# A change to a kernel

A Trainium2 kernel in Tile. Each change is traced through the code before it is run; then its result is given, and at the end why.

## The inputs

From the reference program:

~~~python
D_MODEL = 1024
BATCH = 1
SEQ = 512
DEPTH = 2
N_MIXERS = 3
MEM_LEN = 256
DA_HEADS = 8
DA_HEAD_DIM = 64
DA_QBLOCK = 128
ROPE_THETA = 10000.0
POOL_WINDOWS = (2, 4, 8, 16)
POOL_GROUPS = len(POOL_WINDOWS)
POOL_GROUP_DIM = D_MODEL // POOL_GROUPS
RET_HEADS = 4
RET_QK_DIM = D_MODEL // RET_HEADS
RET_V_DIM = 2 * RET_QK_DIM
RET_CHUNK = 128
XA_HEADS = 4
XA_HEAD_DIM = D_MODEL // XA_HEADS
D_FF = 2816
DEEPNORM_ALPHA = (2 * DEPTH) ** 0.25
DEEPNORM_BETA = (8 * DEPTH) ** -0.25
LN_EPS = 1e-5
N_DA = len(range(0, DEPTH, N_MIXERS))
N_POOL = len(range(1, DEPTH, N_MIXERS))
N_RET = len(range(2, DEPTH, N_MIXERS))
kernel_name = "hybrid_diffattn_pool_retention_deepnorm"
_drawn_inputs = setup_inputs
def setup_inputs(seed: int = 0) -> dict:
    key = jax.random.key(seed)
    ks = jax.random.split(key, 24)
    f32 = jnp.float32
    D, F = D_MODEL, D_FF
    nrm = lambda k, shape, std: jax.random.normal(k, shape, f32) * std
    x = nrm(ks[0], (BATCH, SEQ, D), 1.0)
    mem = nrm(ks[1], (BATCH, MEM_LEN, D), 1.0)
    offset = jax.random.randint(ks[2], (BATCH, 1), 0, 4096, dtype=jnp.int32)
    positions = (jnp.arange(SEQ, dtype=jnp.int32)[None, :] + offset).astype(jnp.int32)
    ffn_w_in = nrm(ks[3], (DEPTH, 2, D, 2 * F), D ** -0.5)
    ffn_w_out = nrm(ks[4], (DEPTH, 2, F, D), F ** -0.5 * DEEPNORM_BETA)
    ln_g = 1.0 + nrm(ks[5], (DEPTH, 4, D), 0.02)
    ln_b = nrm(ks[6], (DEPTH, 4, D), 0.02)
    da_w_qkv = nrm(ks[7], (N_DA, D, 3 * DA_HEADS * 2 * DA_HEAD_DIM), D ** -0.5)
    da_w_o = nrm(ks[8], (N_DA, DA_HEADS * 2 * DA_HEAD_DIM, D),
                 (DA_HEADS * 2 * DA_HEAD_DIM) ** -0.5 * DEEPNORM_BETA)
    da_lam_q = nrm(ks[9], (N_DA, 2, DA_HEAD_DIM), 0.1)
    da_lam_k = nrm(ks[10], (N_DA, 2, DA_HEAD_DIM), 0.1)
    da_subln_g = 1.0 + nrm(ks[11], (N_DA, 2 * DA_HEAD_DIM), 0.02)
    pool_w = nrm(ks[12], (N_POOL, POOL_GROUPS, POOL_GROUP_DIM, POOL_GROUP_DIM),
                 POOL_GROUP_DIM ** -0.5 * DEEPNORM_BETA)
    pool_b = nrm(ks[13], (N_POOL, POOL_GROUPS, POOL_GROUP_DIM), 0.02)
    pool_scale = 1.0 + nrm(ks[14], (N_POOL, D), 0.02)
    ret_w_qkvg = nrm(ks[15], (N_RET, D, 2 * RET_HEADS * RET_QK_DIM + 2 * RET_HEADS * RET_V_DIM),
                     D ** -0.5)
    ret_w_o = nrm(ks[16], (N_RET, RET_HEADS * RET_V_DIM, D),
                  (RET_HEADS * RET_V_DIM) ** -0.5 * DEEPNORM_BETA)
    xa_wq = nrm(ks[17], (DEPTH, D, D), D ** -0.5)
    xa_wkv = nrm(ks[18], (DEPTH, D, 2 * D), D ** -0.5)
    xa_wo = nrm(ks[19], (DEPTH, D, D), D ** -0.5 * DEEPNORM_BETA)
    return {"x": x, "mem": mem, "positions": positions,
            "ffn_w_in": ffn_w_in, "ffn_w_out": ffn_w_out, "ln_g": ln_g, "ln_b": ln_b,
            "da_w_qkv": da_w_qkv, "da_w_o": da_w_o, "da_lam_q": da_lam_q,
            "da_lam_k": da_lam_k, "da_subln_g": da_subln_g,
            "pool_w": pool_w, "pool_b": pool_b, "pool_scale": pool_scale,
            "ret_w_qkvg": ret_w_qkvg, "ret_w_o": ret_w_o,
            "xa_wq": xa_wq, "xa_wkv": xa_wkv, "xa_wo": xa_wo}
def setup_inputs(seed=0):
    import zlib
    import numpy as np
    out = dict(_drawn_inputs(seed))
    spreads = {}
    factors = {'da_lam_q': 8.0, 'da_subln_g': 23.537, 'pool_b': 4.029, 'pool_scale': 25.197}
    for name, (base, spread) in spreads.items():
        noise = np.random.default_rng([zlib.crc32(name.encode()), seed]).standard_normal(out[name].shape)
        drawn = base * np.exp(spread * noise) if base else spread * noise
        out[name] = __import__('jax').numpy.asarray(drawn.astype(out[name].dtype))
    for name, factor in factors.items():
        out[name] = (out[name] * factor).astype(out[name].dtype)
    return out
~~~

## The kernel

This version passes the check below. Parts that the changes do not touch are left out, as marked.

~~~python
import math
from contextlib import ExitStack, contextmanager, nullcontext
import numpy as np
import concourse.bass as bass
import concourse.tile as tile
from concourse import mybir
F32 = mybir.dt.float32
F32R = mybir.dt.float32r
I32 = mybir.dt.int32
AF = mybir.ActivationFunctionType
ALU = mybir.AluOpType
AX = mybir.AxisListType
PSUM = bass.MemoryType.PSUM
P = 128
D = 1024
S = 512
NT = S // P
KC = D // P
DFF = 2816
FC = DFF // P
DEPTH = 2
MEM = 256
ALPHA = (2 * DEPTH) ** 0.25
EPS = 1e-5
DA_H = 8
DA_DK = 64
XA_H = 4
WINDOWS = (2, 4, 8, 16)
LAM_INIT = 0.8 - 0.6 * math.exp(-0.3 * 0)
NEG = -float(2.0**100)
BAND = P + 16
LEAD, GAP = 6000, 900
MAIN = (
# ... lines 34 to 38 left out
W = dict(
# ... lines 40 to 43 left out
    last=1.0,
)
STEPS = (
# ... lines 47 to 49 left out
SC_ORDER = (0, 1, 2, 3)
HALVES = (slice(0, DA_DK), slice(DA_DK, P))
FFN_TURNS = (((0, 1, 2), ()), ((3, 4), (0, 1)), ((5, 6), (2, 3)), ((7, 8), (4, 5)), ((9, 10), (6, 7)))
FFN_LAST = (8, 9, 10)
GATES = {"xa": (0, 1)}
KEEP = 0
LAST = ((0, 0), (0, 1), (1, 0), (1, 1), (0, 2), (1, 2), (0, 3), (1, 3))
TURNS = ((1, 2), (0, 3))
APART, ROUND, LINE = {"ffn": 64, "da": 448, "pool": 64}, 512, 480
INV_FREQ_BITS = (
# ... lines 60 to 64 left out
def _two_pi_pieces():
    two_pi = 2.0 * math.pi
    pieces, rest = [], two_pi
    for bits in (11, 11, 11):
        e = math.floor(math.log2(abs(rest)))
        unit = 2.0 ** (e - bits + 1)
        c = math.floor(rest / unit) * unit
        pieces.append(c)
        rest -= c
    pieces.append(rest)
    return pieces
# ... lines 76 to 91 left out
WAIT = object()
def drain(units):
    for _ in units:
        pass
def few(units, n):
    for _ in range(n):
        next(units, None)
class Trunk:
    def __init__(self, tc, a, out, upto=8):
        self.tc, self.nc, self.a, self.out, self.upto = tc, tc.nc, a, out, upto
        self.side, self.late, self.gates = [], [], []
        self.ln_next_gb, self.kv_bufs = None, 8
        self.apart = APART["ffn"]
    def warm(self, tile, bank, n):
        for _ in range(n):
            self.nc.tensor.matmul(bank, tile[:, :P], tile[:, P:], start=True, stop=True)
    def split(self, hi, lo, src):
        return (
            self.nc.scalar.copy(hi, src),
            self.nc.vector.tensor_sub(lo, src, hi.bitcast(F32)),
        )
    def split_scaled(self, hi, lo, src, scale):
        self.nc.scalar.activation(hi, src, AF.Copy, scale=scale)
        self.nc.vector.scalar_tensor_tensor(
            lo, src, scale, hi.bitcast(F32), ALU.mult, ALU.subtract
        )
    def act(self, tag, shape=(P, S), dtype=F32R):
        return self.phase[tag].tile(list(shape), dtype, tag=tag, name=tag, bufs=self.bufs[tag])
    def pair(self, tag, shape=(P, S)):
        return self.act(tag, shape), self.act(tag, shape)
    def pool(self, name, **k):
        return self.tc.tile_pool(name=name, bufs=1, reuse_waits="tile", **k)
    def pad(self, ctx, nbytes):
        if nbytes:
            pool = ctx.enter_context(self.pool("pad"))
            pool.tile([P, nbytes // 4], F32, tag="pad", name="pad")
    def to_x(self, ctx):
        self.pad(ctx, ROUND - self.apart)
    def to_w(self, ctx):
        self.pad(ctx, self.apart)
    @contextmanager
    def phase_pool(self, gain, spare, **bufs):
        self.gain, self.spare, self.bufs, self.phase = gain, spare, bufs, {}
        with ExitStack() as ctx:
            for t in bufs:
                if t == "_x":
                    self.to_x(ctx)
                elif t == "_w":
                    self.to_w(ctx)
                else:
                    self.phase[t] = self.stage.get(t) or ctx.enter_context(self.pool(t))
            yield
    @contextmanager
    def stage_pools(self, w, raw, order):
        with ExitStack() as ctx:
            self.stage = {}
            for n in order:
                if n == "wh" == order[0]:
                    self.to_w(ctx)
                if n == "mem":
                    self.to_x(ctx)
                self.stage[n] = ctx.enter_context(self.pool(n))
            self.banks = {n: ctx.enter_context(self.pool(n, space=PSUM)) for n in ("px", "py", "yz")}
            self.w_bufs, self.raw_bufs, self.aux_turn = w, raw, 0
            self.raw_rows = 2 if raw == dict(raw=4) else 4
            yield
    def raw_tile(self, shape, tag="raw"):
        return self.stage[tag].tile([P] + list(shape), F32, tag=tag, name=tag, bufs=self.raw_bufs[tag])
    def mm(self, name):
        return self.mmp.tile([P, S], F32, tag="mm", name=name)
    def aux(self, name, tag=None):
        if tag is None:
            tag = list(self.banks)[self.aux_turn % 3]
            self.aux_turn += 1
        return self.banks[tag].tile([P, S], F32, tag=tag, name=name, bufs=2)
    def small(self, tag, shape=(P, 2)):
        return self.smallp.tile(list(shape), F32, tag=tag, name=tag)
    def tmp(self, tag, shape=(P, S)):
        return self.act(tag, shape, F32)
    def mm3(self, out, w, x, start, stop, again=False):
        mm = self.nc.tensor.matmul
        self.first_mm = mm(out, w[0], x[0], start=start, stop=False, skip_group_check=again)
        mm(out, w[0], x[1], start=False, stop=False, skip_group_check=again)
        self.last_mm = mm(out, w[1], x[0], start=False, stop=stop, skip_group_check=again)
        return 3 * max(107, out.shape[-1] * 0.42)
    def weave(self, main, side, gap, lead=0):
        self.clock, credit, weight = 0, -lead, 1.0
        for ns in main:
            ns = ns or 0
            self.clock += ns
            credit += ns
            while credit >= gap * weight:
                credit -= gap * weight
                weight = next(side, WAIT)
                if weight is WAIT:
                    credit, weight = 0, 1.0
                weight = weight or 1.0
        self.clock = float("inf")
        drain(side)
    def raw(self, shape, src):
        t = self.raw_tile(shape)
        self.nc.sync.dma_start(t, src)
        return t
    def raw_cols(self, w, c0, width=256):
        raw = self.raw_tile((8, 256))
        self.last_load = self.nc.sync.dma_start(
            raw[:, :, :width], w[:, c0 : c0 + width].rearrange("(k p) n -> p k n", p=P)
        )
        return raw
    def split_weights(self, hi, lo, src):
        if not self.gates:
            return self.split(hi, lo, src)
        gate = self.gates.pop(0)
        act, dve = self.turned if gate == NT and not self.late else self.ends[min(gate, NT - 1)]
        with self.tc.issue_after(act.ins):
            self.nc.scalar.copy(hi, src)
        with self.tc.issue_after(dve.ins):
            low = self.nc.vector.tensor_sub(lo, src, hi.bitcast(F32))
        if gate == 1:
            self.queue_behind(self.passes[2], low)
    def hl(self, shape, down=False):
        if "dl" in self.bufs:
            self.slot += 1
            if down or self.by_fours and self.slot % 4 == 0:
                n, near, far = 2 * S, self.apart // 4, (ROUND - self.apart) // 4
                views = []
                for tag, extra, at in (("dh", near, 0 if down else near), ("dl", far, far if down else 0)):
                    t = self.act(tag, (P, n + extra))[:, at : at + n]
                    views.append(t.rearrange("p (a b) -> p a b", a=shape[1]))
                return tuple(views)
        return (
            self.stage["wh"].tile(shape, F32R, tag="wh", name="wh", bufs=self.w_bufs),
            self.stage["wl"].tile(shape, F32R, tag="wl", name="wl", bufs=self.w_bufs),
        )
    def cols(self, raw, j):
        w = self.hl([P, 8, P])
        self.split_weights(w[0], w[1], raw[:, :, j * P : (j + 1) * P])
        return w
    def cols_rope(self, c0, wait=False):
        nc = self.nc
        w = self.hl([P, 8, P])
        raw = self.raw_block(self.a["da_w_qkv"][0][:, c0 : c0 + P].rearrange("(k p) n -> p k n", p=P))
        src = raw.rearrange("p a b -> p (a b)").rearrange("p (c h q e) -> p c q h e", h=2, q=2, e=16)
        hi, lo = (t.rearrange("p k (m q h e) -> p (k m) q h e", m=2, q=2, h=2) for t in w)
        nc.scalar.copy(hi, src)
        with self.tc.issue_after(self.turned[1].ins) if wait else nullcontext():
            for q in range(2):
                self.last_low = nc.vector.tensor_sub(
                    lo[:, :, q], src[:, :, q], hi[:, :, q].bitcast(F32)
                )
        return w
    def wide(self, raw):
        got = []
        for j in range(0, 8, 4):
            t = self.hl([P, 4, 256])
            self.split_weights(t[0], t[1], raw[:, j : j + 4])
            got += [(t[0][:, i], t[1][:, i]) for i in range(4)]
        return got
    def rows(self, w, k0, kn, c0, homes=None):
        got = []
        for k in range(0, kn, self.raw_rows):
# ... lines 253 to 264 left out
            for j in range(0, n, 2):
                t = self.hl([P, 2, S])
                self.split_weights(t[0], t[1], raw[:, j : j + 2])
                got += [(t[0][:, i], t[1][:, i]) for i in range(2)]
        return got
    def xs(self, k, t0=0, t1=S):
        h, j = divmod(k, 4)
        return self.xh[h][:, j, t0:t1], self.xl[h][:, j, t0:t1]
    def project(self, out, w, parts=((0, S),)):
        for t0, t1 in parts:
            for k in range(KC):
                yield self.mm3(
                    out[:, t0:t1],
                    (w[0][:, k], w[1][:, k]),
                    self.xs(k, t0, t1),
                    start=k == 0,
                    stop=k == KC - 1,
                )
    def load_gains(self, layer, i):
        got = [self.tmp(tag, (P, D)) for tag in self.gain]
        for t, n in zip(got, ("ln_g", "ln_b")):
            self.nc.sync.dma_start(t, self.a[n][layer, i][None].to_broadcast([P, D]))
        return got
    def begin_ln(self, layer, i, scale):
# ... lines 289 to 294 left out
        self.ln_sums = [
            self.smallp.tile([P, 2], F32, tag=f"sums{t}", name="sums", bufs=1) for t in range(NT)
        ]
        self.last_ln = layer * 4 + i + 1 == self.upto
        self.make_xt = not self.last_ln and self.ln_next != "pool"
        if self.make_xt:
            self.new_xt()
    def ln_add(self, t, half, scale, ps):
        X = self.X[t][:, half * S : (half + 1) * S]
        self.nc.vector.scalar_tensor_tensor(
            X, X, scale, ps, ALU.mult, ALU.add, accum_out=self.ln_sums[t][:, half : half + 1]
        )
    def ln_token(self, t):
# ... lines 308 to 317 left out
        y = [X[:, c] for c in cols]
        sq = self.act(self.spare, (P, D), mybir.dt.bfloat16)
        square = nc.scalar.activation(sq, X, AF.Square, bias=mean, accum_out=var)
        nc.scalar.activation(var, var, AF.Copy, scale=1.0 / D, bias=EPS * self.ln_scale**2)
# ... lines 322 to 335 left out
    def last_summed(self, c0, ps):
# ... lines 337 to 368 left out
        nc.vector.tensor_tensor(e["m0"], e["m0"], e["mean"], ALU.subtract)
        last = nc.vector.scalar_tensor_tensor(e["c"], e["d"], e["m0"], e["c"], ALU.mult, ALU.add)
        with self.tc.issue_after(last.ins):
            for y, c in zip(self.end_y, halves):
                nc.vector.scalar_tensor_tensor(y, X[:, c], e["mean"], g[:, c], ALU.add, ALU.mult)
# ... lines 374 to 378 left out
    def summed(self, half, t, scale, ps):
        self.ln_add(t, half, scale, ps)
        if self.late and (half, t) in TURNS:
            self.turn_late(len(self.late) - 1)
        if half:
            self.ln_token(t)
    def turn_late(self, wait=0):
        while self.late[wait:]:
            t = self.late.pop(0)
            for half in range(2):
                self.turn(t, half)
    def new_xt(self):
        self.xh = [self.xtp.tile([P, 4, S], F32R, tag="xh", name="xh") for _ in range(2)]
        self.xl = [self.xtp.tile([P, 4, S], F32R, tag="xl", name="xl") for _ in range(2)]
        self.factors = self.factor_views()
    def turn(self, t, half, tag="px"):
        bank = tag if "ra" in self.stage else self.turn_banks and self.turn_banks[half]
        pt = self.aux("pt", bank).rearrange("p (c n) -> p c n", c=4)
        c0 = half * S
# ... lines 398 to 407 left out
    def queue_behind(self, ins, first):
        info = mybir.DependencyInfo(mybir.DependencyClass.NoSync, mybir.DependencyReason.DATA)
        self.tc.add_manual_dep(ins.ins, first.ins.name, info, reason="queue_behind")
    def behind(self):
        return self.tc.issue_after(self.last_mm.ins)
    @contextmanager
    def after(self, group):
        with ExitStack() as ctx:
            for i in group:
                ctx.enter_context(self.tc.issue_after(i.ins))
            yield
    def transpose4(self, pt, blocks):
        self.turns = [self.nc.tensor.transpose(pt[:, j], b, self.ident) for j, b in enumerate(blocks)]
        self.last_turn = self.turns[-1]
    def to_tokens(self, parts, w, k0, kn, first, last, scale, homes=(None, None), ready=None):
        nc = self.nc
        ws, order = [None, None], LAST if last else sorted(LAST)
        self.sum_begins, self.sum_ends = [], []
        early = order[:3] if ready else ()
        def weights(half):
            if ws[half] is None:
                ws[half] = self.rows(w, k0, kn, half * S, homes[half])
        def some(ps, half, t, ks):
            o = slice(t * P, (t + 1) * P)
            for k in ks:
                h = parts[k]
                ns = self.mm3(
                    ps, (h[0][:, o], h[1][:, o]), ws[half][k], k == 0, k == kn - 1, bool(early)
                )
                if k == 0:
                    self.sum_begins.append(self.first_mm)
                yield ns
# ... lines 440 to 445 left out
            for turn in out_turns:
                self.queue_behind(turn, self.last_mm)
            yield from some(sums[2], *early[2], (ready - 1,))
        for n, (half, t) in enumerate(order):
            c = slice(half * S, (half + 1) * S)
            weights(half)
            if n < len(early):
                ps = sums[n]
                yield from some(ps, half, t, range(ready, kn))
            else:
                ps = self.mm("ps")
                yield from some(ps, half, t, range(kn))
            self.sum_ends.append(self.last_mm)
            if last:
                self.summed(half, t, scale if first else 1.0, ps)
            else:
                X = self.X[t][:, c]
                nc.vector.scalar_tensor_tensor(
                    X, X, scale if first else 1.0, ps, ALU.mult, ALU.add
                )
                yield None
    def ffn(self, layer, j, ln, beside=()):
        w_in, w_out = self.a["ffn_w_in"][layer, j], self.a["ffn_w_out"][layer, j]
        self.seven_of, self.factors = {}, self.factor_tiles()
        self.slot, self.by_fours = 0, True
        nc, n, beside = self.nc, len(FFN_TURNS), iter(beside)
        at_start = bool(self.load_rest)
        downs = {i: self.down(d, w_out, 2.0 * ALPHA if i == 1 else 1.0) for i, (_, d) in enumerate(FFN_TURNS) if d}
        def start(turn):
            ups = FFN_TURNS[turn][0]
            early = (2, 1, 1) if turn == 0 else (0, 0)
            rest = self.load_rest.pop if turn == 0 and at_start else lambda: lambda: None
            got = [self.up(w_in, u, lane, early[lane], rest() if lane == 0 else None) for lane, u in enumerate(ups)]
            for lane, g in enumerate(got):
                next(g)
                if lane == 1:
                    rest()()
            if turn > 1:
                next(downs[turn])
            return got + [downs[i] for i in downs if i == turn]
        works = start(0)
        if at_start:
            zeros = self.act("hb", (P, P + S), mybir.dt.bfloat16)
            nc.vector.memset(zeros, 0.0)
            idle = self.aux("idle", "yz")
            self.warm(zeros, idle, 7)
            for tag, half in (("px", 0), ("py", 1)):
                for t in self.late[:2]:
                    self.turn(t, half, tag)
# ... lines 495 to 506 left out
        next(works[0])
        act, dve = self.first_split
        if self.begins:
            for late, first in zip(self.begins, (act, dve)):
                self.queue_behind(late, first)
        second = self.second_factors()
# ... lines 513 to 520 left out
        for turn in range(n):
            behind, self.by_fours = turn == n - 1, turn == 0
            for step in range(1 if turn == 0 else 0, 9 if behind else 7):
                if turn == 0 and (step == 3 or step == 2 and at_start):
                    next(second)
                if step == 4:
# ... lines 527 to 535 left out
                if behind and step > 3:
                    few(beside, 2)
                for lane, w in enumerate(works[: None if not behind or step > 1 else -1]):
                    if not (at_start and turn == 0 and lane < 2 and step == 1):
                        next(w, None)
                    if turn == 0 and lane == 1 and step == 2 and at_start:
                        next(works[0])
                    if turn == 0 and lane == 0 and step == 2 and not at_start:
                        next(second)
                    if at_start and turn == 0 and lane == 0 and step == 3:
# ... lines 546 to 550 left out
    def factor_views(self):
        views = [t.rearrange("p a (b n) -> p (a b) n", n=2 * P) for t in self.xh + self.xl]
        got = [v[:, i : i + 4] for v in views for i in (0, 4)]
        return list(zip(got[:4], got[4:]))
    def factor_tiles(self):
        new = lambda: [self.act("xe", (P, 4, 2 * P)) for _ in range(3)]
        return self.factor_views() + list(zip(new(), new()))
    def second_factors(self):
        nc, F, H = self.nc, self.factors, 2 * P
        s1, a21, a11, a12 = (self.tmp("hb", (P, 4, H)) for i in range(4))
        s2 = self.tmp("sr", (P, 4, H))
        def sums():
            for r, (hi, lo) in zip((a11, a12), F):
                nc.vector.tensor_tensor(r, hi.bitcast(F32), lo.bitcast(F32), ALU.add)
# ... lines 565 to 567 left out
        def part(i, x, o=slice(0, H)):
            return self.split(F[i][0][:, :, o], F[i][1][:, :, o], x)
# ... lines 570 to 599 left out
    def up(self, w, u, lane, early, between):
        nc, H = self.nc, 2 * P
        def source(row, col):
            c0 = (col - 1) * DFF + u * H
            return w[(row - 1) * S : row * S, c0 : c0 + H].rearrange("(k p) n -> p k n", p=P)
        def load(tag, *block):
            t = self.raw_tile((4, H), tag)
            self.last_load = nc.sync.dma_start(t, source(*block))
            return t
        def more(t, *block):
            nc.gpsimd.dma_start(t, source(*block), accum_op=ALU.add)
        def operand(raw, *behind):
            v = self.hl([P, 4, H])
            with self.after([act for act, _ in behind]):
                hi = nc.scalar.copy(v[0], raw)
            with self.after([dve for _, dve in behind]):
                lo = nc.vector.tensor_sub(v[1], raw, v[0].bitcast(F32))
            splits.append((hi, lo))
            return v
        def product(ps, v, a, start=False, passes=False):
            if passes or between and start and a == 0:
                by_passes(ps, v, a)
                return
            x = self.factors[a]
            for j in range(2):
                o = slice(j * P, (j + 1) * P)
                for k in range(4):
                    self.mm3(
                        ps[:, j], (v[0][:, k, o], v[1][:, k, o]), (x[0][:, k], x[1][:, k]),
                        start and j == k == 0, j == 1 and k == 3, True,
                    )
        def by_passes(ps, v, a, which=range(3)):
            x = self.factors[a]
            halves = [(n, i, l) for n in range(8) for i, l in ((0, 0), (0, 1))]
            for group in ([halves[:8], halves[8:], [(n, 1, 0) for n in range(8)]][w] for w in which):
                for n, i, l in group:
                    j, k = divmod(n, 4)
                    self.last_mm = nc.tensor.matmul(
                        ps[:, j], v[i][:, k, j * P : (j + 1) * P], x[l][:, k],
                        start=n == i == l == 0, stop=n == 7 and i == 1, skip_group_check=True,
                    )
# ... lines 641 to 644 left out
        sp = lambda: self.tmp("ha" if third else "sp", (P, 2, H))
        yz = "py" if third else "yz"
        ra = load("ra", 1, 1)
        if between:
            between()
        rc = load("rc", 2, 1)
# ... lines 651 to 683 left out
        hr = self.tmp("hr", (P, 2, S))
# ... lines 685 to 734 left out
        elif third:
            self.waiting = u, hr
        else:
            self.seven_of[u] = self.seven(hr)
        yield
    def seven(self, hr):
        nc, H = self.nc, 2 * P
        a11, a12, a21, a22 = hr[:, 0, :H], hr[:, 1, :H], hr[:, 0, H:], hr[:, 1, H:]
        ha, hb = self.pair("ha", (P, 2, H)), self.pair("hb", (P, 5, H))
        self.split(ha[0], ha[1], hr[:, :, :H])
        sr = self.tmp("sr", (P, 4, H))
        s1, s2, s3, s4 = (sr[:, i] for i in range(4))
        nc.vector.tensor_tensor(s1, a22, a21, ALU.subtract)
        nc.vector.scalar_tensor_tensor(s2, s1, -1.0, a11, ALU.mult, ALU.subtract)
        nc.vector.scalar_tensor_tensor(s4, s2, -1.0, a12, ALU.mult, ALU.subtract)
        nc.vector.tensor_tensor(s3, a11, a21, ALU.subtract)
        self.split(hb[0][:, 1:], hb[1][:, 1:], sr)
        self.split(hb[0][:, 0], hb[1][:, 0], a22)
        return [tuple(t[:, i] for t in h) for h, m in ((ha, 2), (hb, 5)) for i in range(m)]
    def down(self, pairs, w, scale):
        nc = self.nc
        r0 = pairs[0] * 2 * P
        rows = w[r0 : r0 + 4 * P].rearrange("(k c p) n -> p c k n", c=2, p=P)
        def load(i, c, half):
            t = self.tmp(f"b{i}", (P, 2, S))
            nc.sync.dma_start(t, rows[:, c - 1, :, (half - 1) * S : half * S])
            return t
# ... lines 762 to 764 left out
        def operand(raw):
            t = self.hl([P, 2, S], True)
            self.split(t[0], t[1], raw)
            return [(t[0][:, i], t[1][:, i]) for i in range(2)]
        def more(t, x):
            nc.vector.tensor_tensor(t, t, x, ALU.add)
        def product(ps, b, a, ws, start=False):
            o = slice(b * P, (b + 1) * P)
            for c, e in ((0, 2 * P), (2 * P, S)):
                for k in range(2):
                    h, l = hs[k][a]
                    self.mm3(
                        ps[:, c:e], (h[:, o], l[:, o]), [w[:, c:e] for w in ws[k]],
                        start and c == k == 0, k == 1 and e == S, True,
                    )
        started = set()
        def add(ps, t, half):
            X = self.X[t][:, half * S : (half + 1) * S]
            by = 1.0 if (t, half) in started else scale
            started.add((t, half))
            op = ALU.subtract if half else ALU.add
            nc.vector.scalar_tensor_tensor(X, X, by, ps, ALU.mult, op)
        B = range(2)
# ... lines 788 to 790 left out
        for b in B:
            xs.append(self.aux("px", "px"))
            product(xs[b], b, 0, ws, True)
            add(xs[b], b, 0)
        yield
        ws = operand(b21)
        for b in B:
            ps = self.aux("py", "py")
            product(ps, b, 1, ws, True)
            add(ps, b, 0)
        yield
# ... lines 802 to 805 left out
        for b in B:
            zs.append(self.aux("pz", "py"))
            product(zs[b], b, 3, ws, True)
            add(zs[b], 2 + b, 1)
        yield
# ... lines 811 to 819 left out
            add(xs[b], b, 1)
        yield
        ws = operand(b12)
        for b in B:
            product(xs[b], b, 5, ws)
            add(xs[b], 2 + b, 1)
        yield
        ws = operand(b11)
        for b in B:
            product(xs[b], b, 2, ws)
            add(xs[b], 2 + b, 0)
        yield
    def plain_down(self, w, layer, j, ln, beside):
        tiles = [[self.raw_tile((2, S), t) for t in ("ra", "ra", "rc")]]
        tiles.append([self.tmp(t, (P, 2, S)) for t in ("b4", "b3", "b2")])
        for half in range(2):
            for t, u in zip(tiles[half], FFN_LAST):
                src = w[u * 2 * P : (u + 1) * 2 * P, half * S : (half + 1) * S]
                self.nc.sync.dma_start(t, src.rearrange("(c p) n -> p c n", p=P))
        yield
        ws = [[], []]
        def operand(half, k):
            t = tiles[half][k]
            if half == 0:
                v = self.hl([P, 2, S])
            elif k < 2:
                v = self.pair("hb", (P, 2, S))
            else:
                v = [[self.act("ha") for c in range(2)] for _ in range(2)]
                for c in range(2):
                    self.split(v[0][c], v[1][c], t[:, c])
                ws[half].append(v)
                return
            self.second = self.split(v[0], v[1], t)[1]
            ws[half].append([[x[:, c] for c in range(2)] for x in v])
        def product(ps, half, t, k, n=slice(0, S)):
            o = slice(t * P, (t + 1) * P)
            for c in range(2):
                h = [x[:, c, o] for x in self.seven_of[FFN_LAST[k]]]
                self.mm3(ps, h, [x[c][:, n] for x in ws[half][k]], k == c == 0, k == 2 and c == 1)
        operand(0, 0)
        yield
        sums = []
        for n, (half, t) in enumerate(LAST):
            if n == 2:
                if (layer, j) == (1, 0):
                    self.pool_bands()
                self.begin_ln(layer, ln, 2.0)
                for k in (1, 2):
# ... lines 869 to 903 left out
    def rope_tables(self):
        nc = self.nc
        r, Sn = self.ropeC, self.ropeS
        t = self.act("hr", (P, 2, S), I32)
        pi32, ang, k, kh = t[:, 0], t[:, 1].bitcast(F32), t[:, 0].bitcast(F32), Sn
        nc.sync.dma_start(pi32, self.a["positions"].to_broadcast([P, S]))
        yield
        V = nc.vector
# ... lines 912 to 915 left out
        M = float(1.5 * 2**23)
        def rounded(dst, src, by):
            V.tensor_scalar(dst, src, float(np.float32(by)), M, ALU.mult, ALU.add)
            yield
            V.tensor_scalar(dst, dst, M, None, ALU.subtract)
            yield
        def less(m, c):
            V.scalar_tensor_tensor(r, m, -c, r, ALU.mult, ALU.add)
# ... lines 924 to 951 left out
    def lam(self):
# ... lines 953 to 958 left out
        d = self.ropep.tile([P, 2], F32, name="lam_d")
        nc.vector.tensor_reduce(d, lq, AX.X, ALU.add)
        nc.scalar.activation(d, d, AF.Exp)
        n = self.ropep.tile([P, 1], F32, name="nlam")
# ... lines 963 to 965 left out
    def raw_block(self, src):
        raw = self.raw_tile((4, 256))
        home = raw.rearrange("p a b -> p (a b)").rearrange("p (k n) -> p k n", k=src.shape[1])
        self.nc.sync.dma_start(home, src)
        return raw
    def da_value_weights(self, h):
        c = 2 * D + h * P
        w = self.a["da_w_qkv"][0][:, c : c + 256].rearrange("(k p) n -> p k n", p=P)
        ws = []
        for j in range(0, KC, 4):
            t = self.hl([P, 4, 256])
            self.split_weights(t[0], t[1], self.raw_block(w[:, j : j + 4]))
            ws += [(t[0][:, i], t[1][:, i]) for i in range(4)]
        return ws
    def da_values(self, ws, t, vs):
        ps = self.mm("v").rearrange("p (t n) -> p t n", t=2)
        for i in range(2):
            o = (t + i) * P
            for k in range(KC):
                yield self.mm3(ps[:, i], self.xs(k, o, o + P), ws[k], k == 0, k == KC - 1)
        self.turn_late()
        v = self.act("v", (P, 2, 2, 2, P))
        ps = ps.rearrange("p t (h n) -> p t h n", h=2)
        self.split(v[:, :, :, 0], v[:, :, :, 1], ps)
        vs += [v[:, i] for i in range(2)]
    def da_rope(self, ps):
        nc = self.nc
        t1, t2 = self.tmp("rt"), self.tmp("rt")
        nc.vector.stream_shuffle(t2, ps, [(i + 16) % 32 for i in range(32)])
        nc.vector.tensor_tensor(t1, ps, self.ropeC, ALU.mult)
        nc.gpsimd.tensor_tensor(t2, t2, self.ropeS, ALU.mult)
        nc.vector.tensor_tensor(t1, t1, t2, ALU.add)
        return t1
    def da_query(self, ps):
        q = self.pair("qk")
        self.split_scaled(q[0], q[1], self.da_rope(ps), DA_DK**-0.5)
        return q
    def da_key(self, ps):
        k = self.pair("qk")
        self.split(k[0], k[1], self.da_rope(ps))
        return k
# ... lines 1007 to 1039 left out
    def da_mix(self, st, i):
        nc = self.nc
        p, sm, rc, cf = st.pop(("m", i))
        with self.tc.issue_after(st["masked"].ins):
            nc.vector.reciprocal(rc, sm[:, 1:2])
            nc.vector.scalar_tensor_tensor(cf, sm[:, 0:1], self.nlam, rc, ALU.mult, ALU.mult)
            nc.vector.scalar_tensor_tensor(p[0], p[1], cf, p[0], ALU.mult, ALU.add)
        st["p", i] = p[0]
    def da_turn(self, st, i):
        pt = self.aux("pt").rearrange("p (c n) -> p c n", c=NT)
        p = st.pop(("p", i))
        self.transpose4(pt, [p[:, j * P : (j + 1) * P] for j in range(i + 1)])
        a = self.pair("a", (P, NT, P))
        with self.tc.high_priority():
            self.split(a[0][:, : i + 1], a[1][:, : i + 1], pt[:, : i + 1])
        st["a", i] = a
# ... lines 1056 to 1085 left out
    def da_scale(self, st):
        o, f = st["o"], st["f"]
        for i in range(NT):
            if st["h"] == DA_H - 1 and i % 2:
                self.nc.vector.tensor_scalar(o[:, i], o[:, i], f[:, i : i + 1], None, ALU.mult)
            else:
                self.nc.scalar.activation(o[:, i], o[:, i], AF.Copy, scale=f[:, i : i + 1])
    def da_turn_out(self, st):
        pt, o = self.aux("pt"), st.pop("o")
        self.transpose4(pt.rearrange("p (c n) -> p c n", c=NT), [o[:, i] for i in range(NT)])
        hi, lo = self.pair("oT")
        self.split_scaled(hi, lo, pt, self.subg)
        return hi, lo
# ... lines 1099 to 1151 left out
    def diff_attention(self, layer, ln):
        self.mask = self.act("mask", (P, S), mybir.dt.bfloat16)
        self.nc.gpsimd.memset(self.mask[:, : S - P], 0.0)
        self.nc.gpsimd.tensor_copy(self.mask[:, S - P :], self.maskr)
        self.heads, self.oT = [], [None] * DA_H
        self.weave(self.da_main(), self.da_side(), GAP)
        self.begin_ln(layer, ln, 1.0)
        home = lambda tag: lambda: self.pair(tag)
        values = lambda: [t[:, i] for t in [self.act("v", (P, 2, S))] for i in range(2)]
        homes = [[home("qk")] * 4, [home("low"), home("low"), values, values]]
        self.turn_banks = "px", "py"
        drain(self.to_tokens(self.oT[4:], self.a["da_w_o"][0], 4, 4, False, True, ALPHA, homes, 3))
    def pool_bands(self):
        nc, L = self.nc, self.layerp
        braw = self.tmp("hb", (P, 4, 2, BAND))
        nc.sync.dma_start(braw, self.a["band"])
        self.bandh, self.bandf = (L.tile([P, 4, BAND], F32R, name=n) for n in ("bandh", "bandf"))
        self.bandl = L.tile([P, 4, 16], F32R, name="bandl")
        nc.scalar.copy(self.bandh, braw[:, :, 0])
        nc.scalar.copy(self.bandf, braw[:, :, 1])
        nc.vector.tensor_sub(
            self.bandl, braw[:, :, 1, :16], self.bandf[:, :, :16].bitcast(F32)
        )
    def pool_loads(self):
        nc = self.nc
        w = self.a["pool_w"][0].rearrange("g k n -> (g k) n")
        self.pool_w = self.tmp("pw", (P, KC, 256))
        nc.sync.dma_start(self.pool_w, w.rearrange("(k p) n -> p k n", p=P))
    def pool_bias(self):
        nc = self.nc
        rows, self.pool_rows = self.a["pool_b"].rearrange("l g c -> l (g c)"), []
        for half in range(2):
            c = slice(half * S, (half + 1) * S)
            sc, bs = self.tmp("p"), self.tmp("p")
            nc.sync.dma_start(sc, self.a["pool_scale"][:, c].to_broadcast([P, S]))
            nc.sync.dma_start(bs, rows[:, c].to_broadcast([P, S]))
            nc.scalar.mul(bs, bs, 1.0 / ALPHA)
            nc.gpsimd.tensor_tensor(bs, bs, sc, ALU.mult)
            self.pool_rows.append((sc, bs))
    def pool_weights(self):
        nc = self.nc
        for half, (sc, bs) in enumerate(self.pool_rows):
            for g in range(2):
                r = self.pool_w[:, 4 * half + 2 * g : 4 * half + 2 * g + 2]
                f = sc[:, None, g * 256 : (g + 1) * 256].to_broadcast([P, 2, 256])
                nc.vector.tensor_tensor(r, r, f, ALU.mult)
        for t in range(NT):
            for half, (sc, bs) in enumerate(self.pool_rows):
                x = self.X[t][:, half * S : (half + 1) * S]
                nc.gpsimd.dma_start(x, bs, accum_op=ALU.add)
# ... lines 1202 to 1259 left out
    def keep_memory(self):
        self.kept = {}
        for c, pair in self.mem_tiles.items():
            self.kept[c] = []
            for t, n in zip(pair, "hl"):
                home = self.dramp.tile([P, 2 * MEM], F32, name=f"kept{c}{n}")
                self.nc.sync.dma_start(home, t.rearrange("p c n -> p (c n)").bitcast(F32))
                self.kept[c].append(home)
    def kept_memory(self):
        self.mem_order, self.memT = tuple(range(KC)), []
        for c in range(0, KC, 2):
            pair = []
            for n, home in zip("hl", self.kept[c]):
                t = self.stage["mem"].tile([P, 2, MEM], F32R, name=f"mem{c}{n}")
                self.nc.sync.dma_start(t.rearrange("p c n -> p (c n)").bitcast(F32), home)
                pair.append(t)
            self.memT += [(pair[0][:, i], pair[1][:, i]) for i in range(2)]
    def load_memory(self, tag):
# ... lines 1278 to 1285 left out
        mem = lambda c, n: home(c).tile([P, 2, MEM], F32R, name=f"mem{c}{n}")
# ... lines 1287 to 1304 left out
        if LINE < 480:
            self.stage["mem"].tile([P, (480 - LINE) // 4], F32, name="mempad")
    def xa_kv(self, w, h):
        kt = self.keys.pop(0) if self.keys else (yield from self.xa_k(w, h))
        return kt, (yield from self.xa_v(w, h))
    def xa_k(self, w, h, raw=None, then=None, turn=True):
        rk = raw or self.raw_cols(w, h * 256)
        ps = self.mm("pk").rearrange("p (c n) -> p c n", c=2)
# ... lines 1313 to 1327 left out
    def kv_tiles(self, shape):
        return tuple(
            self.kvp.tile(list(shape), F32R, tag="kv", name="kv", bufs=self.kv_bufs) for _ in range(2)
        )
# ... lines 1332 to 1388 left out
    def early_kv(self, layer, ln, heads, raws):
        w, keys = self.a["xa_wkv"][layer], {}
        def load_more():
            keys[1] = self.raw_cols(w, 256)
            with self.tc.issue_after(self.last_load.ins):
                self.pool_loads()
            raws.append(self.raw_cols(w, D + 256))
            with self.tc.issue_after(self.last_load.ins):
                self.ln_next_gb = self.load_gains(layer, ln)
        for h in range(heads):
            kt = yield from self.xa_k(w, h, keys.get(h, raws[0]), load_more if h == 0 else None)
            self.kv.append((kt, (yield from self.xa_v(w, h, raws[1 + h]))))
        self.keys.append((yield from self.xa_k(w, heads, turn=False)))
    def xa_main(self, layer):
        wq, wkv = self.a["xa_wq"][layer], self.a["xa_wkv"][layer]
        early = len(self.kv)
        for h in range(XA_H):
# ... lines 1406 to 1427 left out
            if 0 < early and h + early < XA_H:
                self.kv.append((yield from self.xa_kv(wkv, h + early)))
        yield from self.to_tokens(self.oT, self.a["xa_wo"][layer], 0, 4, True, False, ALPHA)
    def xa_side(self):
        for h in range(XA_H):
            while h >= len(self.heads) or self.clock < self.heads[h][0] + 3000:
                yield WAIT
            yield from self.xa_head(*self.heads[h][1])
    def cross_attention(self, layer, ln):
        bufs = dict(q=8, _w=0, oT=10, gb=2) if layer == 0 else dict(q=8, oT=10, gb=2)
        if layer == 0:
            self.kv, self.keys = [], []
            late, mem = self.side_pool("mem"), self.side_pool("mem")
            with self.other_pools():
                self.stage["mem"], self.stage["late"] = mem, late
                with self.phase_pool(("gb", "gb"), "p", pT=6, p=4, kv=8, _x=0, **bufs):
                    self.kvp = self.phase["kv"]
                    with self.tc.high_priority():
# ... lines 1446 to 1450 left out
        else:
            with self.later, self.phase_pool(("gb", "gb"), "p", pT=6, p=4, _x=0, **bufs):
                self.xa(layer, ln)
    def xa(self, layer, ln):
        self.heads, self.oT = [], []
        self.weave(self.xa_main(layer), self.xa_side(), 2500)
        self.begin_ln(layer, ln, 1.0)
        kv = lambda: self.kv_tiles((P, S))
        homes = [[lambda: self.pair("q")] * 4, [kv] * 4]
        drain(self.to_tokens(self.oT[4:], self.a["xa_wo"][layer], 4, 4, False, True, ALPHA, homes))
    def run(self):
        tc, nc, a = self.tc, self.nc, self.a
        with ExitStack() as ctx:
            pool = lambda name, bufs, **k: ctx.enter_context(tc.tile_pool(name=name, bufs=bufs, **k))
# ... lines 1465 to 1471 left out
            c = lambda shape, name, dt=F32: self.constp.tile(shape, dt, name=name)
            self.X = [self.tokp.tile([P, D], F32, name=f"X{t}") for t in range(NT)]
            def load_x(t, c=slice(0, D)):
                return nc.sync.dma_start(self.X[t][:, c], a["x"][0, t * P : (t + 1) * P, c])
            self.ident = c([P, P], "ident")
            nc.sync.dma_start(self.ident, a["ident"])
            load_half = lambda half: [load_x(t, slice(half * S, (half + 1) * S)) for t in range(2)]
            first = load_half(0)
            def second_half():
                info = mybir.DependencyInfo(mybir.DependencyClass.Sync, mybir.DependencyReason.DATA)
                self.tc.add_manual_dep(load_half(1)[0].ins, first[0].ins.name, info, reason="second_half")
            self.load_rest = [lambda: (load_x(2), load_x(3)), second_half]
            self.mhalf = c([P, NT], "mhalf")
            nc.gpsimd.memset(self.mhalf, -0.5)
            self.new_xt()
            self.last_mm = self.begins = self.turn_banks = None
            self.late, self.ln_next = list(range(NT)), "ffn"
            stages = (self.ffn_first, self.mixer, self.cross_attention, self.ffn_second)
            for i in range(self.upto):
                layer, ln = divmod(i, 4)
                stages[ln](layer, ln)
    def side_pool(self, name):
        self.side.append(self.pool(name, side="right"))
        return self.side[-1].__enter__()
    def close_side(self):
        self.side.pop().__exit__(None, None, None)
    def ffn_pools(self):
        self.apart = APART["ffn"]
        return self.stage_pools(3, dict(ra=4, rc=3), ("wh", "wl", "ra", "rc"))
    def other_pools(self, order=("wh", "wl", "raw"), raw=2):
        return self.stage_pools(5, dict(raw=raw), order)
    def ffn_phase(self, **more):
        bufs = dict(b1=1, b3=1, b2=1, b4=1, dl=1, xe=6, dh=1, hb=4, sp=4, ha=4, sr=1, hr=3)
        return self.phase_pool(("hr", "sr"), "sp", **bufs, **more)
    def ffn_first(self, layer, ln):
        with self.ffn_pools():
            if layer == 0:
                self.ropep = self.side_pool("rope")
                with self.ffn_phase():
                    self.ffn(layer, 0, ln, self.da_constants())
            else:
                self.layerp = self.side_pool("pool")
                with self.ffn_phase():
                    self.ffn(layer, 0, ln)
    def ffn_second(self, layer, ln):
        with self.ffn_pools(), self.ffn_phase():
            self.ffn(layer, 1, ln)
    def mixer(self, layer, ln):
        self.apart = APART["pool" if layer else "da"]
        if layer == 0:
            bufs = dict(low=4, rt=2, a=4, o=2, qk=8, _x=0, v=4, _w=0, oT=11, mask=1, p=8)
            with self.other_pools(raw=4), self.phase_pool(("v", "v"), "rt", **bufs):
                self.diff_attention(layer, ln)
            self.close_side()
        else:
            self.later = ExitStack()
            self.later.enter_context(self.stage_pools(4, dict(raw=2), ("wh", "wl", "mem", "p", "raw")))
            self.to_w(self.later)
            self.kvp = self.later.enter_context(self.pool("kv"))
            bufs = dict(p=4, pw=1, gb=2, _x=0, pooled=16, sq=1)
            with self.phase_pool(("gb", "gb"), "sq", **bufs):
                side = self.pool_mixer(layer, ln)
                with self.tc.high_priority():
# ... lines 1535 to 1542 left out
    def da_constants(self):
        nc, a = self.nc, self.a
        c = lambda shape, name, dt=F32: self.ropep.tile(shape, dt, name=name)
# ... lines 1546 to 1558 left out
_INS = [
# ... lines 1560 to 1563 left out
def kernel(**inputs):
    import concourse.bacc as _bacc
    from concourse.bass_utils import run_bass_kernel_spmd as _run
    nc = _bacc.Bacc("TRN2", target_bir_lowering=False, num_devices=1)
    given = {n: np.asarray(inputs[n]) for n in _INS}
    given.update(shape_constants())
    arrays, aps = {}, {}
    for name, a in given.items():
        a = np.ascontiguousarray(a)
        arrays[f"in_{name}_dram"] = a
        aps[name] = nc.dram_tensor(
            f"in_{name}_dram", a.shape, mybir.dt.from_np(a.dtype), kind="ExternalInput"
        ).ap()
    out = nc.dram_tensor("out_0_dram", (1, S, D), F32, kind="ExternalOutput").ap()
# ... lines 1578 to 1582 left out
~~~

## The check

Each version is built for the chip and then run in the instruction-level simulator with its race detector on. The run must end, and the outputs must be finite and agree with the reference within bounds. A version can fail by a data race, a semaphore race, a deadlock, NaN or inf, wrong values, a read of memory that it has not written, or a refusal by the build. The simulator fills memory that was never written with NaN and refuses most reads of bytes that still belong to an earlier tile. Tile gives a tile its slot at its first write; tiles of one tag take their slots in the order in which the code first writes them, while other ready work may be reordered; a deadlock over slots is found when the kernel is built. The race detector takes semaphore waits and drains, with what follows from them, as order. Queue order serves between TensorE's matmuls and transposes, except in the row-tile case below; on another engine it does not order a compute instruction's write after an earlier compute instruction's read, whatever the distance. It also counts as data races, when nothing orders them, two engines on one PSUM bank and 32-partition quadrant, reads included; two matmuls from different row tiles of one tiling mode into one bank and quadrant; and two Pool instructions in which different Q7 cores both read or both write the same 16 partitions, the cores being counted from each operand's start partition. A wait on an engine's compute instruction covers its earlier compute instructions. Most reads of SBUF or PSUM bytes last written under another tensor's name are refused, padding included.

## Change 1, to the kernel above

~~~diff
--- before.py
+++ after.py
@@ -210,15 +210,18 @@
         if gate == 1:
             self.queue_behind(self.passes[2], low)
     def hl(self, shape, down=False):
-        if "dl" in self.bufs:
-            self.slot += 1
-            if down or self.by_fours and self.slot % 4 == 0:
+        if "below" in self.bufs:
+            self.slot += bool(down or self.by_fours)
+            if down or self.by_fours and self.slot % 4 > 1:
                 n, near, far = 2 * S, self.apart // 4, (ROUND - self.apart) // 4
-                views = []
-                for tag, extra, at in (("dh", near, 0 if down else near), ("dl", far, far if down else 0)):
-                    t = self.act(tag, (P, n + extra))[:, at : at + n]
-                    views.append(t.rearrange("p (a b) -> p a b", a=shape[1]))
-                return tuple(views)
+                if self.slot % 2 and not self.below or down == "last":
+                    self.below = down == "last"
+                    t, at = self.act("below", (P, 2 * n + near)), 0 if down else near
+                else:
+                    t, at = self.act("above", (P, 2 * n + far)), far if down else 0
+                return tuple(
+                    t[:, at + i : at + i + n].rearrange("p (a b) -> p a b", a=shape[1]) for i in (0, n)
+                )
         return (
             self.stage["wh"].tile(shape, F32R, tag="wh", name="wh", bufs=self.w_bufs),
             self.stage["wl"].tile(shape, F32R, tag="wl", name="wl", bufs=self.w_bufs),
@@ -467,7 +470,7 @@
     def ffn(self, layer, j, ln, beside=()):
         w_in, w_out = self.a["ffn_w_in"][layer, j], self.a["ffn_w_out"][layer, j]
         self.seven_of, self.factors = {}, self.factor_tiles()
-        self.slot, self.by_fours = 0, True
+        self.slot, self.by_fours, self.below = 0, True, False
         nc, n, beside = self.nc, len(FFN_TURNS), iter(beside)
         at_start = bool(self.load_rest)
         downs = {i: self.down(d, w_out, 2.0 * ALPHA if i == 1 else 1.0) for i, (_, d) in enumerate(FFN_TURNS) if d}
@@ -841,7 +844,7 @@
         def operand(half, k):
             t = tiles[half][k]
             if half == 0:
-                v = self.hl([P, 2, S])
+                v = self.hl([P, 2, S], "last" if k == 0 else False)
             elif k < 2:
                 v = self.pair("hb", (P, 2, S))
             else:
@@ -1497,11 +1500,11 @@
         self.side.pop().__exit__(None, None, None)
     def ffn_pools(self):
         self.apart = APART["ffn"]
-        return self.stage_pools(3, dict(ra=4, rc=3), ("wh", "wl", "ra", "rc"))
+        return self.stage_pools(2, dict(ra=4, rc=3), ("wh", "wl", "ra", "rc"))
     def other_pools(self, order=("wh", "wl", "raw"), raw=2):
         return self.stage_pools(5, dict(raw=raw), order)
     def ffn_phase(self, **more):
-        bufs = dict(b1=1, b3=1, b2=1, b4=1, dl=1, xe=6, dh=1, hb=4, sp=4, ha=4, sr=1, hr=3)
+        bufs = dict(b1=1, b3=1, b2=1, b4=1, above=1, xe=6, below=1, hb=4, sp=4, ha=4, sr=1, hr=3)
         return self.phase_pool(("hr", "sr"), "sp", **bufs, **more)
     def ffn_first(self, layer, ln):
         with self.ffn_pools():
~~~

### Trace

1. The hunks, in the diff's order.
 - `hl`: the key becomes `"below"`. `self.slot` advances only when `down or self.by_fours`. The condition `self.slot % 4 == 0` becomes `self.slot % 4 > 1`. One tile of tag `above` or `below` now carries both the hi and the lo view.
 - `ffn`: adds `self.below = False` beside `slot` and `by_fours`.
 - `plain_down.operand`: the k=0 weights of half 0 ask for `"last"`.
 - `ffn_pools`: `wh` and `wl` drop from 3 to 2 buffers.
 - `ffn_phase`: `dl` becomes `above` and `dh` becomes `below`, in the same places in the order.
 - No PSUM bank or explicit semaphore is touched.

2. Do the views stay inside their tiles? `n = 2 * S` = 1024 words. With `apart` = 64, `near` = 16 and `far` = 112.
 - `below` has 2064 words. With `at` = 16 (up), hi is 16..1040 and lo is 1040..2064, the exact end. With `at` = 0 (down), the end is 2048.
 - `above` has 2160 words. With `at` = 0 the end is 2048. With `at` = 112, lo ends at 2160.
 - `a=shape[1]` is 4 for `[P, 4, H]`, giving 4x256, and 2 for `[P, 2, S]`, giving 2x512. All offsets are multiples of 4 bytes, and every operand starts at partition 0. Every access is in bounds.

3. Does the space still fit?
 - Saved: `wh` 4096 and `wl` 4096, so 8192 bytes per partition.
 - Old pair: `dh` 1040 words = 4160 bytes and `dl` 1136 words = 4544 bytes, together 8704.
 - New pair: 8256 + 8640 = 16896, a growth of 8192. The net change is 0.
 - Modulo 512, `above` leaves 448 as `dl` did, and `below` leaves 64 as `dh` did. The pools from `ra` to `b4` and the start of `above` move down 8192, `xe` moves down 4096, and `hb` onward does not move. The phase offsets that the pads keep are preserved, and the peak is unchanged.

4. The round robin of turn 0, with `by_fours` True.
 - Slot 1: 1 % 4 = 1, so `wh`/`wl` buffer 0. Slot 2: even, so `above`. Slot 3: odd with `self.below` False, so `below`. Slot 4: `wh` buffer 1. Slot 5: `wh` buffer 0 again. Slot 6: `above`; slot 7: `below`; slot 8: `wh` buffer 1.
 - Each reuse is four operands after the previous holder: 5 after 1, 6 after 2, 7 after 3, 8 after 4. Formerly slots 1-3 used three `wh` buffers and slot 4 used `dh`/`dl`, again a distance of four. The first four operands land in four different homes. No early operand needs a slot still held by another.

5. Does sharing one tile between hi and lo lose a wait? The writes are `hi = nc.scalar.copy(v[0], raw)` and then `nc.vector.tensor_sub(v[1], raw, v[0].bitcast(F32))`. The first write of the new tile is the ACT copy, which takes the slot after the former tile's accessors, the matmuls included. The DVE write reads hi, so it follows that copy through a wait. The halves are disjoint bytes. Each view is wholly written under the new tile's name before a matmul reads it, and the 16 or 112 spare words are never read. A matmul reading `v[1]` depends on the DVE write. Neither a race nor an unwritten read arises here. Both DVE inputs start in quadrant 0, so the cross-quadrant hang the Trainium skill describes is not in play.

6. Downs after turn 0. `by_fours` is `turn == 0`, so from turn 1 only downs advance `slot`. Suppose the last up left slot 21: the downs take 22 `above`, 23 `below`, 24 `above`. With a different final count the parity shifts, but the two homes still alternate. Formerly each down operand waited for the single `dh`/`dl`, so two homes only loosen that tag. Each operand's products come right after it, as in `ws = operand(b12)` followed by `product(xs[b], b, 5, ws)`, so its release needs nothing from the next operand.

7. Ups after turn 0 rotate over 2 `wh`/`wl` buffers instead of 3, for two lanes. Can this form a slot cycle? The third up operand's copy waits for the first operand's product. A cycle needs that product to depend on the third copy.
 - The printed `product` accumulates one operand against one factor set into a bank. Lanes after turn 0 get `early` = 0, so they do not ask for operands ahead as turn 0 does.
 - The explicit orders, `after([act ...])` and `after([dve ...])`, send a later split behind earlier splits.
 - The step lines of `up` and the step-4 body of `ffn` are left out, so a lookahead there cannot be counted. The printed lines show no edge from an earlier product to a later split. This remains the open risk.

8. `plain_down`. Operand (0,0) lives until the half-0 sums of `LAST` end, at (0,3). In `wh` with two buffers it would leave one for any remaining ups. The code sends it to `below` instead.
 - `hl` with `"last"`: `slot` advances, the condition holds by `down == "last"`, `self.below` becomes True and `at` = 0. The tile waits only for the former `below` operand, whose products are coded earlier.
 - Any later down operand finds `self.slot % 2 and not self.below` False and takes `above`, whatever its parity. It cannot wait for the long-lived `below`.

9. Operands (0,1) and (0,2) come at `n == 2`. They pass `False`, `by_fours` is False, and they take the two `wh`/`wl` buffers. The k=1 product reads `seven_of[9]` and the k=2 product `seven_of[10]`. Each needs its up finished in code, so no later up contends for `wh`. Half 1 uses `hb` and `ha`. Three operands have three homes: `below`, `wh`, `wh`. This closes.

10. State and stale names. `ffn` resets `slot`, `by_fours` and `below` on each call, and each stage opens new pools. Mixer and attention phases list no `below`, so `hl` falls through to `wh`/`wl` with 4 or 5 buffers and never reads `slot`. No printed line still names `dl` or `dh`. Parts of `last_summed`, `plain_down` and `down` are left out, so a stale name there cannot be excluded.

11. Start of a later FFN. `self.queue_behind(late, first)` puts instructions of the earlier stage behind `first_split`. The first operand still takes `wh` buffer 0. Slots 2 and 3 now wait for whichever earlier tiles lay under `above` and `below`, as slot 4 formerly waited for those under `dl` and `dh`. Which split `first_split` holds is not printed. If it were a later operand waiting on something `begins` holds back, a cycle could follow. No printed line forms it.

12. Weighing. Bounds, bytes, write order and homes all close on printed lines. The riskiest new access is the k=0 weight tile in `below`, held through half 0, and `self.below = down == "last"` keeps later downs off it. The remaining danger is a slot deadlock from two `wh` buffers or the moved early operands, in lines not printed. The forecast is a pass, with deadlock as the likeliest failure.

Verdict before the run: it passes the check (chance of passing: 73 in 100).

### Result

The version passed the check.

## Why change 1 passed

A near version deadlocked:

~~~text
DeadlockException: Deadlock detected!
Tile wh_3795 (needed by I-3797, InstTensorCopy from kernel.py::110) is waiting for a slot of tag 'wh' (without tag= or offset=, a tile's tag is its name) of pool 'wh' (bufs=2); all of that tag's slots are held by wh_3597, wh_3791.
Tile ps_3982 (needed by I-3983, InstMatmult from kernel.py::173) is waiting for a slot of tag 'yz' of pool 'yz' (bufs=2); all of that tag's slots are held by ps_3703, ps_3913.
If the tiles on a line above must be live at the same time, raise bufs= for their tag or give some of them another tag.
  line 1580, in kernel: with tile.TileContext(nc) as tc:
~~~

From that version to this one:

~~~diff
--- before.py
+++ after.py
@@ -212,8 +212,9 @@
     def hl(self, shape, down=False):
         if "below" in self.bufs:
-            self.slot += down or self.by_fours
+            self.slot += bool(down or self.by_fours)
             if down or self.by_fours and self.slot % 4 > 1:
                 n, near, far = 2 * S, self.apart // 4, (ROUND - self.apart) // 4
-                if self.slot % 2:
+                if self.slot % 2 and not self.below or down == "last":
+                    self.below = down == "last"
                     t, at = self.act("below", (P, 2 * n + near)), 0 if down else near
                 else:
@@ -470,5 +471,5 @@
         w_in, w_out = self.a["ffn_w_in"][layer, j], self.a["ffn_w_out"][layer, j]
         self.seven_of, self.factors = {}, self.factor_tiles()
-        self.slot, self.by_fours = 0, True
+        self.slot, self.by_fours, self.below = 0, True, False
         nc, n, beside = self.nc, len(FFN_TURNS), iter(beside)
         at_start = bool(self.load_rest)
@@ -844,5 +845,5 @@
             t = tiles[half][k]
             if half == 0:
-                v = self.hl([P, 2, S])
+                v = self.hl([P, 2, S], "last" if k == 0 else False)
             elif k < 2:
                 v = self.pair("hb", (P, 2, S))
~~~

The easiest place to break is `plain_down`. Its three half-0 weight operands must be live together: every sum of that half runs from `k == c == 0` to `k == 2 and c == 1`, and the first operand is used again by the later half-0 sums. The old stage held them in three `wh`/`wl` buffers; `stage_pools(2, ...)` leaves two.

The near version still wrote `v = self.hl([P, 2, S])`, with `by_fours` off, so all three asked for `wh`. Its message shows that state: `wh_3795` waits while `wh_3597` and `wh_3791` hold both slots. Likely these are the third, first and second operands; the message does not name them so. The holders cannot be released, because half-0 sums still to come read them and those sums also need the third. The wait on `yz` is likely a consequence.

The passing version gives the k=0 operand `"last"`, which `or down == "last"` sends to `below`, leaving two operands for two buffers. `not self.below` then keeps any later down operand off that long-lived tile, and `ffn` resets the flag. `bool(...)` is needed because `down` may now be a string.

The deciding rule comes from the message and the stated slot rule: tiles live together need that many slots of their tag.

On a chip. No chip run of this version is shown, and a pass in the simulator leaves that open.

The trace in hindsight. The forecast was right. Steps 8 and 9 decided it: `below` for k=0 plus two `wh`/`wl` buffers make three homes for three live operands. Recounted, 8192 bytes saved and 8704 growing to 16896 agree, as do the view ends 2064, 2048, 2048 and 2160.



Step 4's meaning of `early`, step 6's supposed slot 21, step 7's lookahead, and the order of the last `down` operands in step 8 rested on left-out lines or a guess; so did part of step 9, since the body under `for k in (1, 2):` is cut. The pass settles the open doubts of steps 7, 10 and 11 for this build: no slot cycle, no stale tag name, no cycle through `first_split`.

To carry over. When a tag loses a buffer, count the tiles of it that one accumulation loop keeps live together in every user of the tag, the tail routine included, and check that any tile moved elsewhere is kept from that home's later users.
